# A change to a kernel

A Trainium2 kernel in Tile. Each change is traced through the code before it is run; then its result is given, and at the end why.

## The inputs

From the reference program:

~~~python
D_MODEL = 1024
BATCH = 1
SEQ = 512
DEPTH = 2
MIX_WIDTH = D_MODEL
CONV_CH = MIX_WIDTH // 2
CONV_GROUPS = 8
CONV_K = 31
DIFF_WIDTH = MIX_WIDTH - CONV_CH
HEAD_DIM = 64
N_DIFF_HEADS = DIFF_WIDTH // (2 * HEAD_DIM)
D_FF = 2816
NUM_BUCKETS = 32
MAX_DISTANCE = 128
BLOCK_Q = 128
EPS = 1e-6
IN_COLS = 2 * CONV_CH + 3 * DIFF_WIDTH
kernel_name = "hybrid_conformer_conv_diffattn_macaron"
_drawn_inputs = setup_inputs
def setup_inputs(seed: int = 0) -> dict:
    key = jax.random.key(seed)
    ks = jax.random.split(key, 24)
    f32 = jnp.float32
    def nrm(k, shape, scale):
        return jax.random.normal(k, shape, f32) * scale
    def gain(k, shape):
        return 1.0 + 0.02 * jax.random.normal(k, shape, f32)
    L = DEPTH
    return {
        "x": jax.random.normal(ks[0], (BATCH, SEQ, D_MODEL), f32),
        "rel_bias": nrm(ks[1], (NUM_BUCKETS, N_DIFF_HEADS), 0.5),
        "ffn1_norm": gain(ks[2], (L, D_MODEL)),
        "ffn1_w_gate": nrm(ks[3], (L, D_MODEL, D_FF), D_MODEL ** -0.5),
        "ffn1_w_up": nrm(ks[4], (L, D_MODEL, D_FF), D_MODEL ** -0.5),
        "ffn1_w_down": nrm(ks[5], (L, D_FF, D_MODEL), D_FF ** -0.5),
        "mix_norm": gain(ks[6], (L, D_MODEL)),
        "w_in": nrm(ks[7], (L, D_MODEL, IN_COLS), D_MODEL ** -0.5),
        "conv_w": nrm(ks[8], (L, CONV_K, CONV_CH), CONV_K ** -0.5),
        "conv_b": nrm(ks[9], (L, CONV_CH), 0.02),
        "conv_norm": gain(ks[10], (L, CONV_CH)),
        "q_norm": gain(ks[11], (L, HEAD_DIM)),
        "k_norm": gain(ks[12], (L, HEAD_DIM)),
        "lambda_q1": nrm(ks[13], (L, HEAD_DIM), 0.1),
        "lambda_k1": nrm(ks[14], (L, HEAD_DIM), 0.1),
        "lambda_q2": nrm(ks[15], (L, HEAD_DIM), 0.1),
        "lambda_k2": nrm(ks[16], (L, HEAD_DIM), 0.1),
        "subln_norm": gain(ks[17], (L, 2 * HEAD_DIM)),
        "w_out": nrm(ks[18], (L, MIX_WIDTH, D_MODEL), MIX_WIDTH ** -0.5),
        "ffn2_norm": gain(ks[19], (L, D_MODEL)),
        "ffn2_w_gate": nrm(ks[20], (L, D_MODEL, D_FF), D_MODEL ** -0.5),
        "ffn2_w_up": nrm(ks[21], (L, D_MODEL, D_FF), D_MODEL ** -0.5),
        "ffn2_w_down": nrm(ks[22], (L, D_FF, D_MODEL), D_FF ** -0.5),
    }
def setup_inputs(seed=0):
    import zlib
    import numpy as np
    out = dict(_drawn_inputs(seed))
    spreads = {}
    factors = {'ffn1_norm': 4.381,
     'conv_norm': 16.654,
     'q_norm': 5.292,
     'k_norm': 6.567,
     'lambda_q1': 2.735,
     'subln_norm': 15.885,
     'ffn2_norm': 6.408}
    for name, (base, spread) in spreads.items():
        noise = np.random.default_rng([zlib.crc32(name.encode()), seed]).standard_normal(out[name].shape)
        drawn = base * np.exp(spread * noise) if base else spread * noise
        out[name] = __import__('jax').numpy.asarray(drawn.astype(out[name].dtype))
    for name, factor in factors.items():
        out[name] = (out[name] * factor).astype(out[name].dtype)
    return out
~~~

## The kernel

This version passes the check below. Parts that the changes do not touch are left out, as marked.

~~~python
import math
from contextlib import ExitStack
import numpy as np
import concourse.bass as bass
import concourse.tile as tile
from concourse import mybir
from concourse._compat import with_exitstack
from concourse.masks import make_identity
F32 = mybir.dt.float32
F32R = mybir.dt.float32r
I32 = mybir.dt.int32
AF = mybir.ActivationFunctionType
ALU = mybir.AluOpType
AX = mybir.AxisListType
P = 128
DEPTH = 2
SEQ = 512
DM = 1024
KT = DM // P
NT = SEQ // P
DFF = 2816
FT = DFF // P
HALF = FT // 2
CC = 512
CT = CC // P
TAPS = 31
PAD = TAPS - 1
HEADS = 4
HD = 64
VD = 2 * HD
NBUCKET = 32
MAXDIST = 128
EPS = 1e-6
MASK = -1e30
RLEN = 640
STATS_AT = 5
IDLE = 9
HS = SEQ // 2
PARTS = ((0, 5, 0), (5, 8, 3), (13, 9, 3))
PLAIN = PARTS[0][1]
PIN = False
SPACE = 392
POOL_TAPS = (TAPS, 0, 0, 10)
_COLS = [
# ... lines 45 to 47 left out
_AT, NPAR = {}, 0
# ... lines 49 to 51 left out
def lambda_init(layer):
    return 0.8 - 0.6 * math.exp(-0.3 * layer)
@with_exitstack
def trunk(ctx: ExitStack, tc: tile.TileContext, xt, par, lamv, relb, onehot,
          gu1, dn1, wag, wqkv, wout, gu2, dn2, out):
    nc = tc.nc
    V, S, G, T = nc.vector, nc.scalar, nc.gpsimd, nc.tensor
    const = ctx.enter_context(tc.tile_pool(name="const", bufs=1))
    small = ctx.enter_context(tc.tile_pool(name="small", bufs=2))
    act = ctx.enter_context(tc.tile_pool(name="act", bufs=1))
    wp = ctx.enter_context(tc.tile_pool(name="wp", bufs=1))
    tmp = ctx.enter_context(tc.tile_pool(name="tmp", bufs=2))
    psum = ctx.enter_context(tc.tile_pool(name="psum", bufs=1, space=bass.MemoryType.PSUM))
    dram = ctx.enter_context(tc.tile_pool(name="dram", bufs=1, space=bass.MemoryType.DRAM))
    def f32(ap):
        return ap.bitcast(F32)
    BANKS = {"mm": 2, "sc": 2, "po": 2, "tp": 1, "y": 1}
    def bank(tag, name):
        return psum.tile([P, 512], F32, tag=tag, name=name, bufs=BANKS[tag])
    RING = {"wraw": 5, "whi": 4, "wlo": 4, "wraw2": 1, "whi2": 2, "wlo2": 2}
    def ring(tag, n=1024):
        dt = F32 if "raw" in tag else F32R
        return wp.tile([P, n], dt, tag=tag, name=tag, bufs=RING[tag])
    def parts_of(raw, hi, lo, eng=None, first=False, pin=False):
        if first:
            V.tensor_scalar(hi, raw, 1.0, None, op0=ALU.mult)
        else:
            S.activation(hi, raw, AF.Copy)
        low = (eng or V).tensor_tensor(out=lo, in0=raw, in1=f32(hi), op=ALU.subtract)
        if pin:
            tc.keep_in_program_order(low)
    def chunk(src, eng=None, pin=False):
        raw, hi, lo = ring("wraw"), ring("whi"), ring("wlo")
        nc.sync.dma_start(raw, src)
        parts_of(raw, hi, lo, eng, pin=pin)
        return hi, lo
    def by_halves(src):
        raw, got = ring("wraw"), []
        nc.sync.dma_start(raw, src)
        for h in (slice(0, 512), slice(512, 1024)):
            got.append((ring("whi2", 512), ring("wlo2", 512)))
            parts_of(raw[:, h], *got[-1])
        return got
    def gather(src, blocks, eng=None):
        raw, hi, lo = ring("wraw"), ring("whi"), ring("wlo")
# ... lines 97 to 106 left out
        return hi, lo
    def mm3(ps, w, x, start, stop, pin=False):
        (wh, wl), (xh, xl) = w, x
        first = T.matmul(ps, wh, xh, start=start, stop=False)
        if pin:
            tc.keep_in_program_order(first)
        T.matmul(ps, wh, xl, start=False, stop=False)
        T.matmul(ps, wl, xh, start=False, stop=stop)
    x = act.tile([P, KT, SEQ], F32, tag="x", name="x")
    acth = act.tile([P, KT, SEQ], F32R, tag="acth", name="acth")
    actl = act.tile([P, KT, SEQ], F32R, tag="actl", name="actl")
    pars = []
    for l in range(DEPTH):
        pt = const.tile([P, NPAR], F32, tag=f"par{l}", name=f"par{l}")
# ... lines 121 to 123 left out
    ones_r = const.tile([P, P + SPACE], F32R, tag="ones_r", name="ones_r")[:, :P]
    V.memset(f32(ones_r), 1.0)
    tc.keep_in_program_order(S.activation(const.tile([P, 1], F32, tag="warm", name="warm"), f32(ones_r[:, :1]), AF.Copy))
    ps = bank("tp", "ps_idle")
    for n in range(IDLE):
        mm = T.matmul(ps, ones_r, ones_r.unsqueeze(1).broadcast_to([P, NT, P]), start=True, stop=True)
# ... lines 130 to 134 left out
        for n, (raw, hi, lo) in enumerate(lead):
# ... lines 136 to 140 left out
    ident = const.tile([P, P], F32, tag="ident", name="ident")
    make_identity(nc, ident)
    ones = const.tile([P, P], F32, tag="ones", name="ones")
    G.memset(ones, 1.0)
    mhalf = const.tile([P, 16], F32, tag="mhalf", name="mhalf")
    G.memset(mhalf, -0.5)
    def col(l, name, i=0):
        c = _AT[name] + i
        return pars[l][:, c : c + 1]
    def rsqrt(v, n, use=""):
        y = small.tile([P, n], F32, tag=f"rs_y{n}{use}", name="rs_y")
        G.tensor_tensor(y, v, mhalf[:, :n], op=ALU.pow)
        return y
    def rows_rstd(s, dim, use="", pin=False):
        ps = bank("y", "ps_rows")
        for j in range(NT):
            mm = T.transpose(ps[:, j * P : (j + 1) * P], s[:, j * P : (j + 1) * P], ident)
            if pin:
                tc.keep_in_program_order(mm)
        v = small.tile([P, NT], F32, tag=f"rowv{use}", name="rowv")
        V.tensor_reduce(v, ps.rearrange("p (j c) -> p j c", j=NT), axis=AX.X, op=ALU.add)
        V.tensor_scalar(v, v, 1.0 / dim, EPS, op0=ALU.mult, op1=ALU.add)
        return rsqrt(v, NT, use), v
    def spread(rc, tag, pin=False):
        ps = bank("y", "ps_spread")
        for j in range(NT):
            mm = T.transpose(ps[:, j * P : (j + 1) * P], rc[:, j : j + 1].broadcast_to([P, P]), ident)
            if pin:
                tc.keep_in_program_order(mm)
        r = act.tile([P, SEQ], F32, tag=tag, name=tag)
        S.activation(r, ps, AF.Copy)
        return r
    class Prep:
        def __init__(self, l, gain):
            self.l, self.gain = l, gain
            self.hi, self.lo = acth, actl
            self.s = tmp.tile([P, SEQ], F32, tag="ssum", name="ssum", bufs=1)
        def tile(self, k, squares=True):
            g = col(self.l, self.gain, k)
            S.activation(self.hi[:, k, :], x[:, k, :], AF.Copy, scale=g)
            V.scalar_tensor_tensor(
                self.lo[:, k, :], x[:, k, :], g, f32(self.hi[:, k, :]), op0=ALU.mult, op1=ALU.subtract
            )
            if squares:
                self.squares(k)
        def squares(self, k, pin=False):
            sq = self.s if k == 0 else tmp.tile([P, SEQ], F32, tag="sq", name="sq")
            square = S.activation(sq, x[:, k, :], AF.Square)
            if pin:
                tc.keep_in_program_order(square)
            if k > 0:
                (V if pin else G).tensor_tensor(self.s, self.s, sq, op=ALU.add)
        def __getitem__(self, k):
            return self.hi[:, k, :], self.lo[:, k, :]
    def wpart(w, b, n=P):
        if isinstance(w, list):
            w, b = w[b // 4], b % 4
        return w[0][:, b * n : (b + 1) * n], w[1][:, b * n : (b + 1) * n]
    def products(pr, w, ps, i, at=None, amid=None):
        got = None
        for k in range(KT):
            if k == at:
                got = amid()
            mm3(ps, wpart(w[i], k), pr[k], k == 0, k == KT - 1, pin=at is not None and k in (0, at))
        return got
    def lead_products(pr, w, ps):
        for k in range(KT):
            for n in range(2):
                for i in range(2):
                    mm3(ps[n][i], wpart(w[n][i], k), pr[k], k == 0, k == KT - 1)
        for k in range(KT):
            pr.squares(k, pin=True)
    def first_products(pr, w, ps, early=False):
        if not early:
            rc, v = rows_rstd(pr.s, DM)
# ... lines 216 to 226 left out
        return rc, v, r
    def turn_tag(turn):
        return ("sc", "po", "mm")[turn % 3]
    def pair_banks(turn):
        tag = turn_tag(turn)
        return [bank(tag, "ps_pair") for _ in range(2)]
    class Halves:
        def __init__(self, fp, pr, r):
            self.th = fp.tile([P, 3, KT // 2, HS], F32R, tag="th", name="th")
            self.tl = fp.tile([P, 3, KT // 2, HS], F32R, tag="tl", name="tl")
            self.whole = []
            free = [f"{t}{n}" for t in ("hh", "hl") for n in range(5, 9)]
            a, b = slice(0, HS), slice(HS, SEQ)
            ht = fp.tile([P, 2, 3, HS], F32, tag="ht", name="ht")
            for j in range(KT // 2):
                for k in (j, j + KT // 2):
                    h = fp.tile([P, SEQ], F32, tag=free.pop(), name="hn")
                    V.scalar_tensor_tensor(h, x[:, k, :], col(pr.l, pr.gain, k), r, op0=ALU.mult, op1=ALU.mult)
                    self.whole.append((k, h))
                (_, ha), (_, hb) = self.whole[-2:]
                t = ht[:, j % 2]
                V.tensor_tensor(t[:, 1], hb[:, b], ha[:, b], op=ALU.subtract)
                V.tensor_tensor(ha[:, b], ha[:, a], ha[:, b], op=ALU.subtract)
                V.scalar_tensor_tensor(t[:, 0], ha[:, b], -1.0, hb[:, b], op0=ALU.mult, op1=ALU.subtract)
                V.scalar_tensor_tensor(t[:, 2], t[:, 0], -1.0, hb[:, a], op0=ALU.mult, op1=ALU.subtract)
                S.activation(self.th[:, :, j, :], t, AF.Copy)
                V.tensor_tensor(self.tl[:, :, j, :], t, f32(self.th[:, :, j, :]), op=ALU.subtract)
        def settle(self):
            for k, h in self.whole:
                S.activation(acth[:, k, :], h, AF.Copy)
                V.tensor_tensor(actl[:, k, :], h, f32(acth[:, k, :]), op=ALU.subtract)
        def get(self, name):
            if name[0] == "t" and name != "t1":
                n = int(name[1]) - 2
                return lambda j: (self.th[:, n, j, :], self.tl[:, n, j, :])
            k0, c = {"b11": (0, 0), "t1": (0, HS), "b21": (KT // 2, 0), "b22": (KT // 2, HS)}[name]
            return lambda j: (acth[:, k0 + j, c : c + HS], actl[:, k0 + j, c : c + HS])
    def pinned(ins, pin=PIN):
        if pin:
            tc.keep_in_program_order(ins)
        return ins
    def halves_of(t):
        return t[:, :HS], t[:, HS:]
    def by_two(t):
        return t.rearrange("p (n c) -> p n c", n=2)
    class Unit:
        WIDE = {"A": ("", 1024), "B": ("", 1024), "C": ("", 1024), "D": ("2", 512)}
        def __init__(self, fp, turn):
            self.fp, self.turn = fp, turn
            self.parts, self.raw, self.cols = {}, {}, {}
        def sums(self, u1, u2, g1, g2, d, m0, m1):
            G.tensor_tensor(d, g1, u1, op=ALU.add)
            G.tensor_tensor(u1, u1, u2, op=ALU.add)
            G.tensor_tensor(m0, u1, g1, op=ALU.add)
            G.tensor_tensor(m1, m0, g2, op=ALU.add)
        def hi(self, k, pin=PIN):
            tag, n = self.WIDE[k]
            hi, lo = ring("whi" + tag, n), ring("wlo" + tag, n)
            self.parts[k] = hi, lo
            pinned(S.activation(hi[:, : self.cols[k]], self.raw[k][:, : self.cols[k]], AF.Copy), pin)
        def lo(self, k, pin=PIN):
            (hi, lo), c = self.parts[k], self.cols[k]
            pinned(V.tensor_tensor(out=lo[:, :c], in0=self.raw[k][:, :c], in1=f32(hi[:, :c]), op=ALU.subtract), pin)
        def w(self, k, b):
            c = slice(b * P, (b + 1) * P)
            return self.parts[k][0][:, c], self.parts[k][1][:, c]
        def product(self, ps, todo, first=False):
            for n, ((wh, wl), (xh, xl)) in enumerate(todo):
                for i, (l, r) in enumerate(((wh, xh), (wh, xl), (wl, xh))):
                    mm = T.matmul(ps, l, r, start=first and i == n == 0, stop=False, skip_group_check=True)
                    if i == n == 0:
                        tc.keep_in_program_order(mm)
        def go(self, ps, wt, xt, first=False):
            self.product(ps, [(self.weights(wt, j), self.feats(xt, j)) for j in range(self.steps)], first)
        def begin(self):
            self.banks = pair_banks(self.turn)
            self.a, self.d = halves_of(self.banks[0])
            self.b, self.c = halves_of(self.banks[1])
            self.keep = self.fp.tile([P, 4, HS], F32, tag="gn", name="keep", bufs=2)
        def body(self, nxt, prev, prev2):
# ... lines 307 to 321 left out
            pinned(S.activation(self.keep[:, :2], by_two(self.banks[0]), AF.Copy))
            if prev:
                prev.finish(0)
            if nxt and self.early_free:
                nxt.lo("B")
            if prev:
                prev.finish(1)
            if nxt:
                nxt.hi("D")
                nxt.lo("D")
            if prev:
                prev.finish(2)
            self.go(self.b, "g2", "b21")
            self.middle()
            if nxt:
                nxt.hi("C")
            if prev2:
                prev2.extras()
            self.go(self.c, "all", "b22")
            self.go(self.a, "g1u2u1", "t2")
            pinned(S.activation(self.keep[:, 2], self.a, AF.Copy))
            self.close()
            if nxt:
                nxt.lo("C")
                if not self.early_free:
                    nxt.hi("B")
                    nxt.lo("B")
        early_free = True
        def early(self):
            pass
        def middle(self):
            pass
        def finish(self, n):
            pass
        def extras(self):
            pass
    class GateUp(Unit):
        steps = KT // 2
        def __init__(self, fp, turn, halves, g, u, n, gated):
            super().__init__(fp, turn)
            self.halves, self.src, self.n, self.gated = halves, (g, u), n, gated
        def load(self):
            u, g = ring("wraw"), ring("wraw")
            nc.sync.dma_start(u, self.src[1])
            nc.sync.dma_start(g, self.src[0])
            d, more = ring("wraw2", 512), ring("wraw")
            h = slice(0, 512), slice(512, 1024)
            self.sums(u[:, h[0]], u[:, h[1]], g[:, h[0]], g[:, h[1]], d, more[:, h[0]], more[:, h[1]])
            self.raw = {"A": u, "B": g, "C": more, "D": d}
            self.cols = {k: n for k, (_, n) in self.WIDE.items()}
        AT = {"u2u1": ("A", 0), "u2": ("A", 4), "g1": ("B", 0), "g2": ("B", 4), "g1u2u1": ("C", 0), "all": ("C", 4),
              "g1u1": ("D", 0)}
        def weights(self, wt, j):
            k, b = self.AT[wt]
            return self.w(k, b + j)
        def feats(self, xt, j):
            return self.halves.get(xt)(j)
        def close(self):
            g, two = self.keep[:, 0::2], by_two(self.banks[1])
            pinned(V.tensor_tensor(two, two, g, op=ALU.add))
            pinned(S.activation(g, two, AF.Silu))
        def rest(self):
            a, d, keep, us = self.a, self.d, self.keep, by_two(self.banks[0])
            self.go(a, "g1u1", "t3")
            pinned(V.tensor_tensor(d, a, keep[:, 3], op=ALU.add))
            pinned(V.tensor_tensor(a, a, keep[:, 1], op=ALU.add))
            pinned(V.scalar_tensor_tensor(us, us, -1.0, keep[:, 0::2], op0=ALU.mult, op1=ALU.mult))
        def finish(self, n):
            self.gated.add(self.n, self.banks[0], n)
        def extras(self):
            self.gated.combine(self.n, self.banks[0])
    class Down(Unit):
        def __init__(self, fp, turn, dn, m0, many, pairs, q, h, after, last):
            super().__init__(fp, turn)
            self.dn, self.m0, self.many, self.steps, self.q, self.h = dn, m0, many, pairs, q, h
            self.after, self.last = after, last
            self.early_free = q > 0
        def load(self):
            A, B = 2 * self.q, 2 * self.q + 1
            whole, over, J = min(self.many, 8), max(self.many - 8, 0), self.steps * P
            def pull(raw, at, m, k, end):
                while k < end:
                    half, f = divmod(self.m0 + k, HALF)
                    b, w = m * HALF + f, 1
                    while (b + w) % 8 and k + w < end and f + w < HALF:
                        w += 1
                    c = b % 8
                    nc.sync.dma_start(raw[:, at : at + w * P], self.dn[half, b // 8][:, c * P : (c + w) * P])
                    at, k = at + w * P, k + w
            u, g, d = ring("wraw"), ring("wraw"), ring("wraw2", 512)
            pull(u, 0, B, 0, whole)
            pull(g, 0, A, 0, whole)
            more = ring("wraw")
            at = {"D": J, "C": 2 * J}
            raw = {"D": d, "C": more}
            where = ("D", "D") if J + 2 * over * P <= 512 else ("D", "C")
            self.ninth = []
            for n, m in enumerate((A, B)):
                k = where[n]
                self.ninth.append((k, at[k] // P))
                pull(raw[k], at[k], m, whole, self.many)
                at[k] += over * P
            def odd_even(t):
                t = t[:, : 2 * J].rearrange("p (j e c) -> p e j c", e=2, c=P)
                return t[:, 0], t[:, 1]
            def row(t, n):
                return t[:, n * J : (n + 1) * J].rearrange("p (j c) -> p j c", c=P)
            self.sums(*odd_even(u), *odd_even(g), row(d, 0), row(more, 0), row(more, 1))
            self.raw = {"A": u, "B": g, "C": more, "D": d}
            self.cols = {"A": whole * P, "B": whole * P, **at}
        def weights(self, wt, j):
            k, b = {"u2u1": ("A", 2 * j), "u2": ("A", 2 * j + 1), "g1": ("B", 2 * j), "g2": ("B", 2 * j + 1),
                    "g1u2u1": ("C", j), "all": ("C", self.steps + j), "g1u1": ("D", j)}[wt]
            return self.w(k, b)
        def feats(self, xt, j):
            return self.h.get(xt, j)
        def plain(self, ps, n, first=False):
            if 2 * self.steps == self.many:
                return
            w = [
                self.w("BA"[n], k) if k < 8 else self.w(*self.ninth[n])
                for k in range(2 * self.steps, self.many)
            ]
            self.product(ps, zip(w, self.h.hh[2 * self.steps :]), first)
        def spare(self):
            if 2 * self.steps < self.many:
                self.ps = bank(("tp", "y")[self.q % 2], "ps_d")
                self.plain(self.ps, 1, first=True)
        def early(self):
            if self.early_free:
                self.spare()
        def middle(self):
            if self.early_free and not self.last:
                self.plain(self.banks[1], 0)
        def into(self, m, ps, scale):
            pinned(V.scalar_tensor_tensor(
                by_two(x[:, m, :]), ps, scale, by_two(x[:, m, :]), op0=ALU.mult, op1=ALU.add
            ))
        def close(self):
            A, B = 2 * self.q, 2 * self.q + 1
            two, keep = by_two(self.banks[1]), self.keep
            if not self.early_free or self.last:
                self.plain(self.banks[1], 0)
            pinned(V.tensor_tensor(two, two, keep[:, 0::2], op=ALU.add))
            self.into(A, two, 0.5)
            self.after(A)
            if not self.early_free:
                self.spare()
            if 2 * self.steps < self.many:
                two = by_two(self.ps)
                pinned(V.tensor_tensor(two, two, keep[:, 1::2], op=ALU.subtract))
                self.into(B, two, 0.5)
        def rest(self):
            self.go(self.a, "g1u1", "t3")
            B = 2 * self.q + 1
            if 2 * self.steps < self.many:
                self.into(B, self.a.unsqueeze(1).broadcast_to([P, 2, HS]), -0.5)
            else:
                pinned(V.tensor_tensor(self.d, self.a, self.keep[:, 3], op=ALU.add))
                pinned(V.tensor_tensor(self.a, self.a, self.keep[:, 1], op=ALU.add))
                self.into(B, by_two(self.banks[0]), -0.5)
            self.after(B)
    class Gated:
        def __init__(self, fp, pairs):
            self.fp, self.pairs = fp, pairs
            self.hh, self.sums, self.held, self.slots = [], [], {}, []
        def part(self):
            if not self.slots:
                ht = self.fp.tile([P, 3, SEQ], F32R, tag="ht", name="hs")
                self.slots = [lambda n=n: ht[:, n] for n in range(3)]
                tags = [(act, "rb", None)] + [(self.fp, f"s{n}", None) for n in range(5)]
                tags += [(tmp, "ssum", 1), (tmp, "sq", None), (tmp, "sq", None)]
                self.slots += [
                    lambda pool=pool, tag=tag, bufs=bufs: pool.tile(
                        [P, SEQ], F32R, tag=tag, name="hs", **({"bufs": bufs} if bufs else {}))
                    for pool, tag, bufs in tags
                ]
            return self.slots.pop(0)()
        def plain(self, n, us):
            hi = self.fp.tile([P, SEQ], F32R, tag=f"hh{n}", name="hh")
            lo = self.fp.tile([P, SEQ], F32R, tag=f"hl{n}", name="hl")
            S.activation(hi, us, AF.Copy)
            V.tensor_tensor(lo, us, f32(hi), op=ALU.subtract)
            self.hh.append((hi, lo))
        def paired(self, n):
            return n < 2 * self.pairs
        def add(self, n, us, step):
            a, b = slice(0, HS), slice(HS, SEQ)
            first = self.paired(n) and n % 2 == 0
            if step == 0:
                if first:
                    self.held[n] = self.fp.tile([P, SEQ], F32, tag=("hh8", "hl8")[n // 2 % 2], name="hold")
                    pinned(S.activation(self.held[n], us, AF.Copy))
                else:
                    self.part_hi(n, us)
            if step == 1:
                if first:
                    pinned(V.tensor_tensor(us[:, b], self.held[n][:, a], us[:, b], op=ALU.subtract))
                    self.part_hi(n, us)
                else:
                    self.part_lo(us)
            if step == 2 and first:
                self.part_lo(us)
        def part_hi(self, n, us):
            hi = self.fp.tile([P, SEQ], F32R, tag=f"hh{n}", name="hh")
            lo = self.fp.tile([P, SEQ], F32R, tag=f"hl{n}", name="hl")
            pinned(S.activation(hi, us, AF.Copy))
            self.hh.append((hi, lo))
        def part_lo(self, us):
            hi, lo = self.hh[-1]
            pinned(V.tensor_tensor(lo, us, f32(hi), op=ALU.subtract))
        def combine(self, n, us):
            if not self.paired(n) or n % 2 == 0:
                return
            a, b = slice(0, HS), slice(HS, SEQ)
            t = self.held[n - 1]
            pinned(V.tensor_tensor(t[:, b], us[:, b], t[:, b], op=ALU.subtract))
            pinned(V.scalar_tensor_tensor(t[:, a], t[:, a], -1.0, t[:, b], op0=ALU.mult, op1=ALU.subtract))
            pinned(V.scalar_tensor_tensor(us[:, a], us[:, a], -1.0, t[:, a], op0=ALU.mult, op1=ALU.subtract))
            hi, lo, four = (self.part() for _ in range(3))
            pinned(S.activation(hi, t, AF.Copy))
            pinned(S.activation(four[:, a], us[:, a], AF.Copy))
            pinned(V.tensor_tensor(lo, t, f32(hi), op=ALU.subtract))
            pinned(V.tensor_tensor(four[:, b], us[:, a], f32(four[:, a]), op=ALU.subtract))
            self.sums.append((hi, lo, four))
        def get(self, name, j):
            a, b = slice(0, HS), slice(HS, SEQ)
            if name == "t4":
                return self.sums[j][2][:, a], self.sums[j][2][:, b]
            hi, lo = self.sums[j][:2] if name in ("t2", "t3") else self.hh[2 * j + (name[0] == "b" and name[1] == "2")]
            c = a if name in ("b11", "b21", "t2") else b
            return hi[:, c], lo[:, c]
    def ffn(pr, gu, dn, after, turn, lead=None, aside=None):
        with tc.tile_pool(name="ffn", bufs=1) as fp:
            r = halves = None
            held, h = [], Gated(fp, 0)
            for m in range(PLAIN):
                if m == 4 and aside:
                    aside()
                if lead and m < 2:
                    w = lead[m]
                else:
                    w = [(by_halves if lead and m == 2 else chunk)(gu[m, 0]), chunk(gu[m, 1])]
                held.append((m, w, pair_banks(turn + m)))
                if m == 0:
                    continue
                if m == 1 and lead:
                    lead_products(pr, [h[1] for h in held], [h[2] for h in held])
                    continue
                if m == 1:
                    _, _, r = first_products(pr, [h[1] for h in held], [h[2] for h in held])
                elif r is None:
                    rc = products(pr, w, held[-1][2][0], 0, 4, lambda: rows_rstd(pr.s, DM, pin=True)[0])
                    r = products(pr, w, held[-1][2][1], 1, 3, lambda: spread(rc, "rb", pin=True))
                else:
                    for i in range(2):
                        products(pr, w, held[-1][2][i], i)
                for n, _, ps in held:
                    gs = fp.tile([P, 2, SEQ], F32, tag="gn", name="gs", bufs=2)
# ... lines 581 to 586 left out
                held = []
                if not halves:
                    halves = Halves(fp, pr, r)
            turn += PLAIN
            halves.settle()
            blocks = [divmod(kk, HALF) for kk in range(PLAIN)]
            blocks = [(half, m * HALF + f) for m in range(KT) for half, f in blocks]
            w = None
            for m in range(KT):
                ps = bank(turn_tag(turn + m // 2), "ps_d")
                for kk in range(PLAIN):
                    b = m * PLAIN + kk
                    if b % 8 == 0:
                        w = gather(dn, blocks[b : b + 8])
                    mm3(ps, wpart(w, b % 8), h.hh[kk], kk == 0, kk == PLAIN - 1)
                V.scalar_tensor_tensor(x[:, m, :], ps, 0.5, x[:, m, :], op0=ALU.mult, op1=ALU.add)
            turn += KT // 2
            units = []
            for m0, many, pairs in PARTS[1:]:
                h = Gated(fp, pairs)
                for n in range(many):
                    units.append(GateUp(fp, turn, halves, gu[m0 + n, 0], gu[m0 + n, 1], n, h))
                    turn += 1
                end = m0 + many == FT
                for q in range(KT // 2):
                    units.append(Down(fp, turn, dn, m0, many, pairs, q, h, after if end else lambda m: None,
                                      end and q == KT // 2 - 1))
                    turn += 1
            units[0].load()
            for k in "ABDC":
                units[0].hi(k, False)
                units[0].lo(k, False)
            for n, unit in enumerate(units):
                unit.body(units[n + 1] if n + 1 < len(units) else None, units[n - 1] if n else None,
                          units[n - 2] if n > 1 else None)
            units[-1].rest()
        return turn
    skew = []
    def make_bias():
        ext = small.tile([NBUCKET + 1, HEADS], F32, tag="relb", name="relb", bufs=1)
        V.memset(ext, MASK)
        nc.gpsimd.dma_start(ext[:NBUCKET, :], relb)
        d1 = dram.tile([HEADS, RLEN], F32, tag="d1", name="d1")
        for a, n in ((0, 512), (512, RLEN - 512)):
            oh = tmp.tile([P, SEQ], F32, tag="sq", name="oneh")[: NBUCKET + 1, :n]
            nc.gpsimd.dma_start(oh, onehot[:, a : a + n])
            row = tmp.tile([P, SEQ], F32, tag="sq", name="brow")[:HEADS, :n]
# ... lines 634 to 637 left out
        d2 = dram.tile([HEADS, P, RLEN], F32, tag="d2", name="d2")
# ... lines 639 to 641 left out
    def make_scalars():
        for l in range(DEPTH):
            t = tmp.tile([P, SEQ], F32, tag="sq", name="lamv")
# ... lines 645 to 649 left out
            d = small.tile([P, 2], F32, tag="lamd", name="lamd", bufs=1)
            V.tensor_reduce(d, pr, axis=AX.X, op=ALU.add)
            e = small.tile([P, 2], F32, tag="lame", name="lame", bufs=1)
            S.activation(e, d, AF.Exp)
            nl = const.tile([P, 1], F32, tag=f"nlam{l}", name=f"nlam{l}")
            V.scalar_tensor_tensor(nl, e[:, 1:2], -lambda_init(l), e[:, 0:1], op0=ALU.add, op1=ALU.subtract)
            nlam.append(nl)
            g = const.tile([P, 2], F32, tag=f"gq{l}", name=f"gq{l}")
# ... lines 658 to 663 left out
            g = const.tile([P, 1], F32, tag=f"gsub{l}", name=f"gsub{l}")
            G.tensor_scalar(g, col(l, "subln_norm"), math.sqrt(VD) * (1.0 - lambda_init(l)), None, op0=ALU.mult)
            gsub.append(g)
            g = const.tile([P, CT], F32, tag=f"ghalf{l}", name=f"ghalf{l}")
# ... lines 668 to 672 left out
    def mixer(l, pr, after, turn):
        with tc.tile_pool(name="mix", bufs=1) as mp, tc.tile_pool(name="mt", bufs=2) as mt:
# ... lines 675 to 678 left out
            def conv_in(c):
# ... lines 680 to 683 left out
                if c == 1:
# ... lines 685 to 687 left out
                    row["eps"] = small.tile([P, NT], F32, tag="rowe", name="rowe")
                    V.tensor_scalar(row["eps"], v, HD * EPS, None, op0=ALU.mult)
                    S.activation(small.tile([P, NT], F32, tag="rowx", name="rowx"), row["eps"], AF.Exp)
# ... lines 691 to 693 left out
                for n, _, ps in held:
                    gl = mt.tile([P, SEQ], F32, tag="gl", name="gl", bufs=1)
# ... lines 696 to 699 left out
                    u = mp.tile([P, PAD + SEQ], F32, tag="u", name="u", bufs=4)
# ... lines 701 to 704 left out
            qz = mp.tile([P, 2, HEADS, SEQ], F32, tag="qz", name="qz")
            kt = mp.tile([P, HEADS, SEQ], F32, tag="kt", name="kt")
            vv = mp.tile([P, NT, HEADS, VD], F32, tag="vv", name="vv")
            wts, qns = {}, {}
            def project(which, pair):
# ... lines 710 to 724 left out
                for n, j in enumerate(js):
                    sq = tmp.tile([P, SEQ], F32, tag="sq", name="sq")
                    S.activation(sq, ps[n], AF.Square)
                    V.tensor_reduce(ss[:, n, :], sq.rearrange("p (g d) -> p g d", d=HD), axis=AX.X, op=ALU.add)
                v = small.tile([P, 2, 8], F32, tag="qkv", name="qkv", bufs=2)
                V.tensor_tensor(v, ss, ep, op=ALU.add)
                rq = rsqrt(v.rearrange("p j g -> p (j g)"), 16).rearrange("p (j g) -> p j g", j=2)
                for n, j in enumerate(js):
                    qn = mt.tile([P, SEQ], F32, tag="e0", name="qn", bufs=4)
# ... lines 734 to 738 left out
            def project_values(j):
                if 2 not in wts:
                    wts[2] = [chunk(wqkv[l, 2, kc], G) for kc in range(KT // 2)]
                t = slice(j * P, (j + 1) * P)
                ps = bank("mm", "ps_v")
                for k in range(KT):
                    wh, wl = wpart(wts[2][k // 2], k % 2, 512)
                    xh, xl = pr[k]
                    T.matmul(ps, xh[:, t], wh, start=k == 0, stop=False)
                    T.matmul(ps, xh[:, t], wl, start=False, stop=False)
                    T.matmul(ps, xl[:, t], wh, start=False, stop=k == KT - 1)
                S.activation(vv[:, j].rearrange("p h d -> p (h d)"), ps, AF.Copy, scale=row["c"][:, j : j + 1])
            def to_features(which, pair):
                for j in (2 * pair, 2 * pair + 1):
                    qn, pt = qns[which, j]
                    for h in range(HEADS):
                        T.transpose(pt[:, h * P : (h + 1) * P], qn[:, h * P : (h + 1) * P], ident)
                    pt = pt.rearrange("p (h t) -> p h t", h=HEADS)
                    t = slice(j * P, (j + 1) * P)
                    if which == 1:
                        S.activation(kt[:, :, t], pt, AF.Copy)
                    else:
                        for m in range(2):
                            S.activation(qz[:, m, :, t], pt, AF.Copy, scale=gq[l][:, m : m + 1])
            ch, cl = acth, actl
            ys = [None] * CT
            csum = mp.tile([P, SEQ], F32, tag="csum", name="csum")
            def conv_square(c, y):
                if c == 0:
                    S.activation(csum, y, AF.Square)
                else:
                    sq = mt.tile([P, SEQ], F32, tag="csq", name="csq", bufs=1)
                    S.activation(sq, y, AF.Square)
                    G.tensor_tensor(csum, csum, sq, op=ALU.add)
                if c == CT - 1:
                    for k in range(CT):
                        tc.keep_in_program_order(
                            G.tensor_scalar(ys[k], ys[k], ghalf[l][:, k : k + 1], None, op0=ALU.mult)
                        )
            def conv_taps(c, n, then=None):
                wc = _AT["conv_w"] + c * TAPS
                yp = None
                if n:
                    yp = mp.tile([P, SEQ], F32, tag="yp%d" % (n < TAPS), name="yp")
                    G.tensor_scalar(yp, us[c][:, 0:SEQ], pars[l][:, wc : wc + 1], col(l, "conv_b", c),
                                    op0=ALU.mult, op1=ALU.add)
                    for t in range(1, n):
                        p = mt.tile([P, SEQ], F32, tag="prod", name="prod")
# ... lines 787 to 807 left out
            def conv_finish(rcv):
                rcv = spread(rcv, "rb")
                for c in range(CT):
                    z = ys[c]
                    G.tensor_tensor(z, z, rcv, op=ALU.mult)
                    th = bank("y", "ps_th")
                    S.activation(th, z, AF.Tanh)
                    V.scalar_tensor_tensor(z, th, 1.0, z, op0=ALU.add, op1=ALU.mult)
                    S.activation(ch[:, c, :], z, AF.Copy)
                    G.tensor_tensor(cl[:, c, :], z, f32(ch[:, c, :]), op=ALU.subtract)
            steps = [(i, h) for i in reversed(range(NT)) for h in range(HEADS)]
            sums, pos, maps, ats = {}, {}, {}, {}
            def softmaxes(i, h):
                W = (i + 1) * P
                tq = slice(i * P, W)
                if h == 0:
                    sums[i] = small.tile([P, 2, HEADS], F32, tag="sums", name="sums")
                scs = [bank(tag, "ps_sc")[:, :W] for tag in ("sc", "po")]
                e0 = mt.tile([P, SEQ], F32, tag="e0", name="e", bufs=4)[:, :W]
# ... lines 827 to 829 left out
                for m, (sc, e) in enumerate(zip(scs, (e0, scs[1]))):
                    mn = small.tile([P, 1], F32, tag=f"mn{m}", name="mn")
# ... lines 832 to 836 left out
                r2 = small.tile([P, 1], F32, tag="r2", name="r2")
                V.reciprocal(r2, sm[:, 1, h : h + 1])
                c2 = small.tile([P, 1], F32, tag="c2", name="c2")
# ... lines 840 to 842 left out
            def keys_first(i, h):
                pt = bank("tp", "ps_at")
                for j in range(i + 1):
                    t = slice(j * P, (j + 1) * P)
                    T.transpose(pt[:, t], maps[i, h][:, t], ident)
                at = mt.tile([P, SEQ], F32, tag="at", name="at")
                S.activation(at[:, : (i + 1) * P], pt[:, : (i + 1) * P], AF.Copy)
                ats[i, h] = at
            def values(i, h):
# ... lines 852 to 859 left out
                se = small.tile([P, HEADS], F32, tag="se", name="se")
                S.activation(se, sums[i][:, 0, :], AF.Square, scale=math.sqrt(VD * EPS))
                sq = tmp.tile([P, SEQ], F32, tag="sq", name="sq")
                S.activation(sq, po, AF.Square)
                so = small.tile([P, HEADS], F32, tag="so", name="so")
# ... lines 865 to 867 left out
                ov = mt.tile([P, HEADS, VD], F32, tag="ov", name="ov")
# ... lines 869 to 874 left out
            def block_out(i):
                tq = slice(i * P, (i + 1) * P)
                po = pos[i]
                for h in range(HEADS):
                    T.transpose(po[:, h * P : (h + 1) * P], outs[i][:, h, :], ident)
                pt = po.rearrange("p (h t) -> p h t", h=HEADS)
                S.activation(ch[:, CT:, tq], pt, AF.Copy, scale=gsub[l])
                V.scalar_tensor_tensor(
                    cl[:, CT:, tq], pt, gsub[l], f32(ch[:, CT:, tq]), op0=ALU.mult, op1=ALU.subtract
                )
            def attend(n):
                if n < len(steps):
                    softmaxes(*steps[n])
                if 2 <= n < len(steps) + 2:
                    keys_first(*steps[n - 2])
                if 3 <= n < len(steps) + 3:
                    values(*steps[n - 3])
                if n >= 5 and steps[n - 5][1] == HEADS - 1:
                    block_out(steps[n - 5][0])
# ... lines 894 to 904 left out
            bias = mp.tile([P, HEADS, SEQ], F32, tag="bias", name="bias")
# ... lines 906 to 912 left out
            def next_wo():
                wo.append(chunk(wout[l, 0, len(wo)], G, pin=True))
# ... lines 915 to 940 left out
    for k in range(KT):
        pr.tile(k, squares=False)
    def aside():
        make_scalars()
        make_bias()
    turn = 0
    for l in range(DEPTH):
        nxt = {}
        def then(l2, gain):
            def after(m):
                if m == 0:
                    nxt["p"] = Prep(l2, gain)
                nxt["p"].tile(m)
            return after
        def last(m):
            nc.sync.dma_start(out[m], x[:, m, :])
        turn = ffn(pr, gu1[l], dn1[l], then(l, "mix_norm"), turn, *((lead, aside) if l == 0 else ()))
        mixer(l, nxt["p"], then(l, "ffn2_norm"), turn)
        turn = ffn(nxt["p"], gu2[l], dn2[l], then(l + 1, "ffn1_norm") if l + 1 < DEPTH else last, 0)
# ... lines 960 to 974 left out
def _layout(inp):
    a = {k: np.asarray(v) for k, v in inp.items()}
    L = DEPTH
# ... lines 978 to 1007 left out
_ORDER = ["xt", "par", "lamv", "relb", "onehot", "gu1", "dn1", "wag", "wqkv", "wout", "gu2", "dn2"]
def kernel(**inputs):
# ... lines 1010 to 1013 left out
    args = [
        nc.dram_tensor(f"in_{n}", arrays[n].shape, mybir.dt.from_np(arrays[n].dtype), kind="ExternalInput").ap()
        for n in _ORDER
    ]
    args.append(nc.dram_tensor("out_0", (KT, P, SEQ), F32, kind="ExternalOutput").ap())
# ... lines 1019 to 1024 left out
~~~

## The check

Each version is built for the chip and then run in the instruction-level simulator with its race detector on. The run must end, and the outputs must be finite and agree with the reference within bounds. A version can fail by a data race, a semaphore race, a deadlock, NaN or inf, wrong values, a read of memory that it has not written, or a refusal by the build. The simulator fills memory that was never written with NaN and refuses most reads of bytes that still belong to an earlier tile. Tile gives a tile its slot at its first write; tiles of one tag take their slots in the order in which the code first writes them, while other ready work may be reordered; a deadlock over slots is found when the kernel is built.

## Change 1, to the kernel above

~~~diff
--- before.py
+++ after.py
@@ -36,7 +36,7 @@
 STATS_AT = 5
 IDLE = 9
 HS = SEQ // 2
-PARTS = ((0, 5, 0), (5, 8, 3), (13, 9, 3))
+PARTS = ((0, 5, 0), (5, 8, 4), (13, 9, 3))
 PLAIN = PARTS[0][1]
 PIN = False
 SPACE = 392
@@ -271,8 +271,8 @@
         return t.rearrange("p (n c) -> p n c", n=2)
     class Unit:
         WIDE = {"A": ("", 1024), "B": ("", 1024), "C": ("", 1024), "D": ("2", 512)}
-        def __init__(self, fp, turn):
-            self.fp, self.turn = fp, turn
+        def __init__(self, fp):
+            self.fp = fp
             self.parts, self.raw, self.cols = {}, {}, {}
         def sums(self, u1, u2, g1, g2, d, m0, m1):
             G.tensor_tensor(d, g1, u1, op=ALU.add)
@@ -335,31 +335,34 @@
             self.middle()
             if nxt:
                 nxt.hi("C")
-            if prev2:
-                prev2.extras()
+            if prev2 and not prev2.soon:
+                prev2.combine()
             self.go(self.c, "all", "b22")
             self.go(self.a, "g1u2u1", "t2")
             pinned(S.activation(self.keep[:, 2], self.a, AF.Copy))
             self.close()
+            if prev and prev.soon:
+                prev.combine()
             if nxt:
                 nxt.lo("C")
                 if not self.early_free:
                     nxt.hi("B")
                     nxt.lo("B")
-        early_free = True
+        early_free, soon = True, False
         def early(self):
             pass
         def middle(self):
             pass
         def finish(self, n):
             pass
-        def extras(self):
+        def combine(self):
             pass
     class GateUp(Unit):
         steps = KT // 2
-        def __init__(self, fp, turn, halves, g, u, n, gated):
-            super().__init__(fp, turn)
+        def __init__(self, fp, halves, g, u, n, gated):
+            super().__init__(fp)
             self.halves, self.src, self.n, self.gated = halves, (g, u), n, gated
+            self.soon = n == 2 * gated.pairs - 1 and n + 1 == len(gated.at)
         def load(self):
             u, g = ring("wraw"), ring("wraw")
             nc.sync.dma_start(u, self.src[1])
@@ -388,14 +391,14 @@
             pinned(V.scalar_tensor_tensor(us, us, -1.0, keep[:, 0::2], op0=ALU.mult, op1=ALU.mult))
         def finish(self, n):
             self.gated.add(self.n, self.banks[0], n)
-        def extras(self):
+        def combine(self):
             self.gated.combine(self.n, self.banks[0])
     class Down(Unit):
-        def __init__(self, fp, turn, dn, m0, many, pairs, q, h, after, last):
-            super().__init__(fp, turn)
+        def __init__(self, fp, dn, m0, many, pairs, q, h, after, early_free, last):
+            super().__init__(fp)
             self.dn, self.m0, self.many, self.steps, self.q, self.h = dn, m0, many, pairs, q, h
             self.after, self.last = after, last
-            self.early_free = q > 0
+            self.early_free = early_free
         def load(self):
             A, B = 2 * self.q, 2 * self.q + 1
             whole, over, J = min(self.many, 8), max(self.many - 8, 0), self.steps * P
@@ -482,8 +485,12 @@
                 self.into(B, by_two(self.banks[0]), -0.5)
             self.after(B)
     class Gated:
-        def __init__(self, fp, pairs):
+        def __init__(self, fp, pairs, many):
             self.fp, self.pairs = fp, pairs
+            self.at = [8, *range(many - 1)] if many > 8 else list(range(many))
+            self.hold = "hh7", "hl7"
+            if many <= 8:
+                self.hold = "hh8", "hl8"
             self.hh, self.sums, self.held, self.slots = [], [], {}, []
         def part(self):
             if not self.slots:
@@ -510,7 +517,7 @@
             first = self.paired(n) and n % 2 == 0
             if step == 0:
                 if first:
-                    self.held[n] = self.fp.tile([P, SEQ], F32, tag=("hh8", "hl8")[n // 2 % 2], name="hold")
+                    self.held[n] = self.fp.tile([P, SEQ], F32, tag=self.hold[n // 2 % 2], name="hold")
                     pinned(S.activation(self.held[n], us, AF.Copy))
                 else:
                     self.part_hi(n, us)
@@ -523,8 +530,8 @@
             if step == 2 and first:
                 self.part_lo(us)
         def part_hi(self, n, us):
-            hi = self.fp.tile([P, SEQ], F32R, tag=f"hh{n}", name="hh")
-            lo = self.fp.tile([P, SEQ], F32R, tag=f"hl{n}", name="hl")
+            hi = self.fp.tile([P, SEQ], F32R, tag=f"hh{self.at[n]}", name="hh")
+            lo = self.fp.tile([P, SEQ], F32R, tag=f"hl{self.at[n]}", name="hl")
             pinned(S.activation(hi, us, AF.Copy))
             self.hh.append((hi, lo))
         def part_lo(self, us):
@@ -554,7 +561,7 @@
     def ffn(pr, gu, dn, after, turn, lead=None, aside=None):
         with tc.tile_pool(name="ffn", bufs=1) as fp:
             r = halves = None
-            held, h = [], Gated(fp, 0)
+            held, h = [], Gated(fp, 0, PLAIN)
             for m in range(PLAIN):
                 if m == 4 and aside:
                     aside()
@@ -601,17 +608,21 @@
                     mm3(ps, wpart(w, b % 8), h.hh[kk], kk == 0, kk == PLAIN - 1)
                 V.scalar_tensor_tensor(x[:, m, :], ps, 0.5, x[:, m, :], op0=ALU.mult, op1=ALU.add)
             turn += KT // 2
-            units = []
+            units, downs = [], []
             for m0, many, pairs in PARTS[1:]:
-                h = Gated(fp, pairs)
-                for n in range(many):
-                    units.append(GateUp(fp, turn, halves, gu[m0 + n, 0], gu[m0 + n, 1], n, h))
-                    turn += 1
+                h = Gated(fp, pairs, many)
+                gates = [GateUp(fp, halves, gu[m0 + n, 0], gu[m0 + n, 1], n, h) for n in range(many)]
                 end = m0 + many == FT
-                for q in range(KT // 2):
-                    units.append(Down(fp, turn, dn, m0, many, pairs, q, h, after if end else lambda m: None,
-                                      end and q == KT // 2 - 1))
-                    turn += 1
+                units += gates[:1] + downs + gates[1:]
+                downs = [
+                    Down(fp, dn, m0, many, pairs, q, h, after if end else lambda m: None, q > 0 or not end,
+                         end and q == KT // 2 - 1)
+                    for q in range(KT // 2)
+                ]
+            units += downs
+            for unit in units:
+                unit.turn = turn
+                turn += 1
             units[0].load()
             for k in "ABDC":
                 units[0].hi(k, False)
~~~

### Trace

1. The diff, hunk by hunk.
- `PARTS` middle entry: 3 pairs becomes 4 for the group of 8 blocks at 5.
- `Unit.__init__` drops `turn`; it is set later by `unit.turn = turn`.
- `body`: `extras` becomes `combine`, run for `prev2` unless `soon`, or for `prev` after `close()` when `soon`.
- `GateUp` gains `soon`, `Down` gains the parameter `early_free`.
- `Gated` gains `many`, `at` (number of the `hh`/`hl` tag for entry n) and `hold` (two tags for held copies).
- `add` takes the held tag from `self.hold`; `part_hi` takes its tags from `self.at`.
- `ffn`: the first gate unit of a group now goes ahead of the `Down` units of the group before it.

2. Four pairs for eight blocks. In `Down.load`, `many` = 8 and `steps` = 4 give `whole` = 8, `over` = 0, J = 512. `D` has 512 columns: `row(d, 0)` is 0:512. `C` has 1024: `row(more, 0)` and `row(more, 1)` are 0:512 and 512:1024. `at` stays D = 512, C = 1024, and nothing is pulled for a ninth. `2 * self.steps == self.many` skips `plain`, `spare` and their banks, and `rest` takes the branch that adds `keep[:, 3]` and `keep[:, 1]`. The indices fit.

3. Slots in `part()`: three from `ht`, then `rb`, five `s` tags and three from `tmp`, 12 in all. Four combines pop 3 × 4 = 12. The list is exactly used up, with no pop from an empty list.

4. `turn`. `begin` uses `pair_banks(self.turn)`, and the loop `for unit in units` sets `turn` before the first `body`. `load` and `hi` do not read it. The name is defined in time.

5. Order of the units, by hand. Group 1 (G1, 8 blocks): `units += gates[:1] + [] + gates[1:]` gives indices 0 to 7. Group 2 (G2, 9 blocks) gives index 8 = G2 gate 0, indices 9 to 12 = G1 `Down` q = 0 to 3, indices 13 to 20 = G2 gates 1 to 8. Then come the four G2 `Down` units, 21 to 24.

6. `soon`. For G1, n = 7: 7 == 2·4 − 1 and 8 == `len(at)`, so it is true. For G2, n = 5 meets the first test, but 6 is not 9, so it is false everywhere. G1's last combine therefore runs at the end of body 8, ahead of body 9, where `Down` first needs `sums[3]`. `prev.finish` 0 to 2 of that gate comes earlier in body 8. The data are ready in time, and with `not prev2.soon` body 9 does not combine a second time.

7. Tags. G1 has `at` = 0..7 and `hold` = hh8, hl8. Its held copies for n = 0, 2, 4, 6 alternate hh8, hl8, hh8, hl8; the last reader of held[6] is the combine in body 8. G2 has `at` = [8, 0, 1, ..., 7] and `hold` = hh7, hl7. G2 gate 0 stores its high and low parts in hh8 and hl8, which are free by then. This part closes.

8. Does G2 gate 0 need a held copy as well? `paired(0)` is 0 < 6, and 0 is even, so `first` is true. In step 0, `self.fp.tile([P, SEQ], F32, tag=self.hold[n // 2 % 2], name="hold")` gives tag hh7. The pool is `tile_pool(name="ffn", bufs=1)`, and this call passes no `bufs=` of its own: one slot for this tag. This `finish(0)` runs in the body after gate 0, which is body 9, G1's first `Down`.

9. Who owns hh7 at that moment? G1's n = 7 wrote it through `part_hi` with `self.at[7]` = 7, in body 8. Its readers: `get` returns `self.hh[2 * j + 1]` for b21 and b22, so j = 3 reads `hh[7]`. `Down.feats` calls that with `steps` = 4, in `self.go(self.b, "g2", "b21")` and `self.go(self.c, "all", "b22")`, for every q. The last readers are thus in body 12. The copy `S.activation(self.held[n], us, AF.Copy)` of G2 gate 0 cannot get its slot until the matmuls of body 12 are done.

10. Can that copy simply wait till then? Its source `us` is `banks[0]` of unit 8. With s the `turn` of unit 8, its banks carry tag `("sc", "po", "mm")[s % 3]`, two buffers each, both taken by `pair_banks`. Unit 11 has `turn` s + 3, the same tag, and takes two banks again. Its first writes into both need the release of both banks of unit 8, `banks[0]` included. That release follows the held copy, the subtraction `self.held[n][:, a], us[:, b]`, and `part_hi`/`part_lo`, all of which depend on held[0] having a slot.

11. Could body 12's reads of hh7 go ahead of unit 11's matmuls? `product` calls `tc.keep_in_program_order(mm)` on the first matmul of every product, so the products of unit 12 stay behind those of unit 11. Unit 11 itself also reads `hh[7]` in `self.go(self.b, "g2", "b21")`, where `self.b` is a half of its `banks[1]`. Body 11's own last reads of hh7 thus need the pair of banks too. `PIN = False` frees the activation and vector steps to move, but no move breaks the data dependences.

12. The cycle: held[0] of G2 waits for hh7; hh7 is released after the products of units 11 and 12; unit 11's products wait for `banks[0]` of unit 8; that bank is released only after held[0] has been written and used. Does some lines-left-out part of `body` break it? Body's lines 307 to 321 are not shown, but the loop uses only printed lines: `begin`, `go`, `finish`, and the bank copied by `self.keep[:, :2]` from `by_two(self.banks[0])`, which shows that `banks[0]` of every unit is written before that point.

13. Did the earlier code have it? There the held tags were hh8 and hl8 for all groups, G1 of 8 blocks used only hh0 to hh7, and G2 gate 0 came after all of G1's `Down` units. So neither a hold tag nor a hi tag belonged to data that a later `Down` still had to read.

14. Remaining places. The `early_free` argument is `q > 0 or not end`: true for all G1 units, false only for G2 q = 0. With no unpaired block in G1, `early` and `middle` do nothing there. `Gated(fp, 0, PLAIN)` uses `plain`, whose tags are still `hh{n}`. The new operands use the same engines and memories as before, and no GpSimd instruction gains a PSUM operand, which the Trainium skill's PSUM page forbids.

15. Weighing. The arithmetic of the four-pair split and the moved combine hold up. The placement of G2 gate 0 before G1's `Down` units, with `hold` = hh7 while hh7 still carries G1's eighth block, closes a circle of slot waits on every schedule. It is met when the scheduler allots slots, before any run. The forecast is a deadlock found at build.

Verdict before the run: it deadlocks (chance of passing: 4 in 100).

### Result

The version deadlocked.

~~~text
DeadlockException: Deadlock detected!
Tile hold_2112 (needed by I-2113, InstActivation from kernel.py::521) is waiting for a slot of tag 'hh7' of pool 'ffn' (bufs=1); all of that tag's slots are held by hh_1973.
Tile whi2_2369 (needed by I-2371, InstActivation from kernel.py::286) is waiting for a slot of tag 'whi2' (without tag= or offset=, a tile's tag is its name) of pool 'wp' (bufs=2); all of that tag's slots are held by whi2_2119, whi2_2245.
Tile ps_pair_2305 (needed by I-2325, InstMatmult from kernel.py::296) is waiting for a slot of tag 'mm' of pool 'psum' (bufs=2); all of that tag's slots are held by ps_pair_1910, ps_pair_2306.
Tile whi_2337 (needed by I-2339, InstActivation from kernel.py::286) is waiting for a slot of tag 'whi' (without tag= or offset=, a tile's tag is its name) of pool 'wp' (bufs=4); all of that tag's slots are held by whi_2197, whi_2213, whi_2261, whi_2321.
Tile wraw2_2420 (needed by I-2422, InstTensorTensor from kernel.py::278) is waiting for a slot of tag 'wraw2' (without tag= or offset=, a tile's tag is its name) of pool 'wp' (bufs=1); all of that tag's slots are held by wraw2_2294.
If the tiles on a line above must be live at the same time, raise bufs= for their tag or give some of them another tag.
  line 1030, in kernel: with tile.TileContext(nc, schedule_with_timeline_sim=True) as tc:
~~~

## Trying a fix

Steps 8 to 12 found it: hold_2112 waits for 'hh7', held by hh_1973, while the 'mm' banks of ps_pair_1910 stay taken. The repair must hoist a gate that needs no held copy: the unpaired n = 8 fits hh8 and hl8, with `hh` filled by index.

~~~diff
--- before.py
+++ after.py
@@ -488,9 +488,9 @@
         def __init__(self, fp, pairs, many):
             self.fp, self.pairs = fp, pairs
-            self.at = [8, *range(many - 1)] if many > 8 else list(range(many))
+            self.at = list(range(many))
             self.hold = "hh7", "hl7"
             if many <= 8:
                 self.hold = "hh8", "hl8"
-            self.hh, self.sums, self.held, self.slots = [], [], {}, []
+            self.hh, self.sums, self.held, self.slots = [None] * many, [], {}, []
         def part(self):
             if not self.slots:
@@ -510,5 +510,5 @@
             S.activation(hi, us, AF.Copy)
             V.tensor_tensor(lo, us, f32(hi), op=ALU.subtract)
-            self.hh.append((hi, lo))
+            self.hh[n] = hi, lo
         def paired(self, n):
             return n < 2 * self.pairs
@@ -527,14 +527,14 @@
                     self.part_hi(n, us)
                 else:
-                    self.part_lo(us)
+                    self.part_lo(n, us)
             if step == 2 and first:
-                self.part_lo(us)
+                self.part_lo(n, us)
         def part_hi(self, n, us):
             hi = self.fp.tile([P, SEQ], F32R, tag=f"hh{self.at[n]}", name="hh")
             lo = self.fp.tile([P, SEQ], F32R, tag=f"hl{self.at[n]}", name="hl")
             pinned(S.activation(hi, us, AF.Copy))
-            self.hh.append((hi, lo))
-        def part_lo(self, us):
-            hi, lo = self.hh[-1]
+            self.hh[n] = hi, lo
+        def part_lo(self, n, us):
+            hi, lo = self.hh[n]
             pinned(V.tensor_tensor(lo, us, f32(hi), op=ALU.subtract))
         def combine(self, n, us):
@@ -614,4 +614,6 @@
                 gates = [GateUp(fp, halves, gu[m0 + n, 0], gu[m0 + n, 1], n, h) for n in range(many)]
                 end = m0 + many == FT
+                if 2 * pairs < many:
+                    gates = gates[-1:] + gates[:-1]
                 units += gates[:1] + downs + gates[1:]
                 downs = [
~~~

Gate 8 goes first and writes only hh8 and hl8, free after the combine in body 8. Gate 0 is now unit 13, so its held copy asks for hh7 in body 14, after the last reads in body 12. Held[4] leaves hh7 in the body of gate 7, before entry 7 claims it. No tag is added. The left-out call of `plain` likely passes indices 0 to 4; that and the unseen part of `body` are the remaining risks. Chance of passing: 85 in 100.

The patched version passed the check.

The run confirms that the patched version builds and ends with right values; it was not run on a chip. The patch cures the fault and keeps one gate unit ahead of the `Down` units, giving up only that this is gate 0. It guesses that the left-out call of `plain` passes 0 to 4.

"'mm' banks of ps_pair_1910": that is one bank. "The repair must hoist": a separate tag for the held copy would also break the wait, if SBUF has room for it. "writes only hh8 and hl8": gate 8 writes its banks and `keep` too. `self.at` is now the identity and could go.

## Why change 1 failed

The rule is that a new tile of a `bufs=1` tag waits for the last reader of the old one. It comes from the code and the message. If that reader in turn needs a bank that is drained through the new tile, no order ends the wait. Before the change every gate of the nine-block group came after the eight-block group's `Down` units, and the held copies used `hh8` and `hl8`, which that group's entries never took.

On a chip. The build stops while the instructions are being ordered, so no program exists and nothing reaches a chip.

The trace in hindsight. The forecast was right. Step 8 decided it, with steps 9 to 12 closing the circle.

The result adds one detail to step 10: of the two banks of that tag, one had already passed on, likely to the third `Down` unit's second bank, and only the first remained stuck. Step 11's "thus need the pair of banks too" does not follow from the data alone: `begin` puts both `self.b` and `self.c` in `banks[1]`, so unit 11's reads of `hh[7]` wait for `banks[0]` only because the first matmul of each product keeps program order behind the product that writes `banks[0]`. Step 12 rested on left-out lines of `body`; the message's waits agree with it. Step 3's 12 pops and step 7's tags for the eight-block group recount correctly, and the patched version keeps the four-pair split and those tags and passes.

To carry over. When units are reordered so that one runs before the readers of an older group, check every tag that it writes, temporary copies included, against what those readers still hold. Then check whether those readers, or work that is kept in order ahead of them, also need a bank or another slot that the moved unit releases only after that write.
